# A change to a kernel

A Trainium2 kernel in raw Bass. Each change is traced through the code before it is run; then its result is given, and at the end why.

## The inputs

From the reference program:

~~~python
D_MODEL = 1024
BATCH = 1
SEQ = 256
DEPTH = 2
N_A = DEPTH // 2
N_B = DEPTH - N_A
H_A = 16
NOPE_A = 64
ROPE_A = 32
V_A = 64
Q_LORA = 768
KV_LORA = 256
WIDTH_A = H_A * V_A
QBLOCK = 128
H_B = 16
HD_B = 64
WIDTH_B = H_B * HD_B
MOBA_BLOCK = 256
MOBA_TOPK = 3
QCHUNK = 8
THETA = 10000.0
LN_EPS = 1e-5
RMS_EPS = 1e-6
ALPHA = (2 * DEPTH) ** 0.25
BETA = (8 * DEPTH) ** (-0.25)
DEPTH_2 = 1
EPS = 1e-6
GRID_W = 64
D_MIX = D_MODEL
GLA_HEADS = 4
GLA_DK = 64
GLA_DV = 128
GLA_KEY_WIDTH = GLA_HEADS * GLA_DK
GLA_WIDTH = GLA_HEADS * GLA_DV
GLA_GATE_RANK = 16
GLA_GATE_NORM = 16.0
GLA_CHUNK = 64
ATT_HEADS = 8
ATT_KV_HEADS = 2
ATT_HEAD_DIM = 64
ATT_WIDTH = ATT_HEADS * ATT_HEAD_DIM
ATT_KV_WIDTH = ATT_KV_HEADS * ATT_HEAD_DIM
Q_BLOCK = 128
ROPE_THETA = 10000.0
N_GROUPS = 8
EXPERTS_PER_GROUP = 8
N_EXPERTS = N_GROUPS * EXPERTS_PER_GROUP
TOP_K = 2
D_EXPERT = 512
MOE_BLOCK = 128
D_IN = 2336
_drawn_inputs = setup_inputs
def setup_inputs(seed=0):
    out = dict(first_inputs(seed))
    for name, value in second_inputs(seed + 1).items():
        if name != "x":
            out[name + "_2"] = value
    return out
def setup_inputs(seed=0):
    import zlib
    import numpy as np
    out = dict(_drawn_inputs(seed))
    spreads = {}
    factors = {'mla_q_norm': 8.0,
     'mla_kv_norm': 8.0,
     'gla_up_fwd_bias_2': 3.324,
     'gla_up_bwd_bias_2': 2.951,
     'gla_out_gain_2': 6.815,
     'q_norm_gain_2': 3.028,
     'k_norm_gain_2': 4.171,
     'att_out_gain_2': 3.177,
     'norm2_gain_2': 2.891,
     'b_group_2': 6.954,
     'b_expert_2': 8.0,
     'final_gain_2': 2.834}
    for name, (base, spread) in spreads.items():
        noise = np.random.default_rng([zlib.crc32(name.encode()), seed]).standard_normal(out[name].shape)
        drawn = base * np.exp(spread * noise) if base else spread * noise
        out[name] = __import__('jax').numpy.asarray(drawn.astype(out[name].dtype))
    for name, factor in factors.items():
        out[name] = (out[name] * factor).astype(out[name].dtype)
    return out
~~~

## The kernel

This version passes the check below. Parts that the changes do not touch are left out, as marked.

~~~python
from contextlib import ExitStack
import numpy as np
import concourse.bass as bass
from concourse import mybir
ALU = mybir.AluOpType
ACT = mybir.ActivationFunctionType
AX = mybir.AxisListType
F32 = mybir.dt.float32
BF16 = mybir.dt.bfloat16
I32 = mybir.dt.int32
P = 128
D = 1024
SEQ = 256
TILES = SEQ // P
KD = D // P
H = 16
NOPE, ROPE, VD = 64, 32, 64
QKD = NOPE + ROPE
Q_LORA, KV_LORA = 768, 256
HD = 64
# ... lines 21 to 24 left out
RMS_EPS = 1e-6
GH, GDK, GDV = 4, 64, 128
GW = GH * GDK
CHUNK = 64
NCHUNK = SEQ // CHUNK
QH, KVH = 8, 2
# ... lines 31 to 41 left out
BLOCKS = (
    [("mla_w_in", 8, a, n) for a, n in ((0, 512), (512, 512), (1024, 416), (1440, 320), (1760, 320))]
    + [("mla_w_uq", 6, 384 * b, 384) for b in range(4)]
    + [("mla_w_ukv", 2, 0, 2048)]
    + [("mla_w_o", 8, 512 * b, 512) for b in range(2)]
# ... lines 47 to 53 stand in the diff
for _name, _n, _tile_outer in (("mla_w_in", 5, 0), ("mla_w_uq", 4, 0), ("mla_w_ukv", 4, 0), ("mla_w_o", 2, 1),
                               ("moba_w_kv", 4, 0), ("moba_w_in", 4, 0), ("moba_w_o", 2, 1),
                               ("w_in_2", 5, 0), ("w_out_2", 2, 1)):
# ... lines 57 to 60 left out
JOB = {job: n for n, job in enumerate(JOBS)}
# ... lines 62 to 66 left out
KV_ORDER = [(way, step) for step in range(SEQ // 64 - 1) for way in range(2)]
# ... lines 68 to 75 left out
GAIN_Q, GAIN_N1, GAIN_MIX, GAIN_ROWS = 0, 8, 16, 24
# ... lines 77 to 95 left out
    src, dst = i[:, None], i[None, :]
# ... lines 97 to 113 left out
def const_layout():
    at, out = 0, {}
# ... lines 116 to 119 left out
def build(nc, t):
    where, const_cols = const_layout()
    with ExitStack() as ctx:
        def sb(name, shape, dt=F32):
            return ctx.enter_context(nc.sbuf_tensor(name, shape, dt))
        def sem(name):
            return ctx.enter_context(nc.semaphore(name))
        bank = [ctx.enter_context(nc.psum_tensor(f"bank{i}", [P, 512], F32)) for i in range(8)]
        proj_bank = bank[0:2]
        tr_bank = bank[2:4]
        score_bank = [bank[4], bank[5], bank[0], bank[1]]
        out_bank = bank[6:8]
        ring = sb("ring", [P, RING, SLOT])
        consts = sb("consts", [P, const_cols])
        res = sb("res", [P, TILES, D])
        xt = sb("xt", [P, KD, SEQ])
        gate = sb("gate", [P, TILES, D])
        wide = sb("wide", [P, TILES, D])
        val = sb("val", [P, TILES, D])
        qk = sb("qk", [P, 8192])
        stage = sb("stage", [P, 4, 512])
        probs = sb("probs", [P, 4, 256])
# ... lines 142 to 148 stand in the diff
        causal_b = sb("causal_b", [P, P], BF16)
        var = sb("var", [P, RSQRT_COLS])
# ... lines 151 to 158 left out
        def const(name):
            a, n = where[name]
            return consts[:, a:a + n]
        ident = const("ident")
        q_t, k_t = qk[:, 0:4096], qk[:, 4096:8192]
        q_a = q_t.rearrange("p (h s) -> p h s", h=H)
        k_a = k_t.rearrange("p (h s) -> p h s", h=H)
# ... lines 166 to 168 left out
        q_g = qk[:, 0:1024].rearrange("p (h s) -> p h s", h=QH // 2)
        k_g = qk[:, 1024:1536].rearrange("p (h s) -> p h s", h=KVH)
        exp_q = qk[:, 1536:2560].rearrange("p (d a s) -> p d a s", d=2, a=2)
        exp_k = qk[:, 2560:3584].rearrange("p (d a s) -> p d a s", d=2, a=2)
        exp_b = qk[:, 3584:4608].rearrange("p (d a s) -> p d a s", d=2, a=2)
        q_in = qk[:, 4608:5632].rearrange("p (d a s) -> p d a s", d=2, a=2)
        k_out = qk[:, 5632:6656].rearrange("p (t d n) -> p t d n", t=2, d=2)
        gla_t = qk[:, 6656:7680].rearrange("p (c s) -> p c s", c=4)
        z_t = qk[:, 7680:7936]
        gla_qk = stage[:, 0:2, :]
        decay = stage[:, 2:4, :]
        state = xt.rearrange("p c s -> p (c s)").rearrange("p (n a e) -> p n a e", n=4, a=2)
        state_b = val[:, :, 512:1024].rearrange("p t (a e) -> p t a e", a=2)
        att_q = gate[:, :, 512:1024]
        att_kv = sb("att_kv", [P, TILES, 256])
        key2 = probs_t
        z_in = sb("z_in", [P, TILES, 32])
# ... lines 186 to 198 left out
        g_exp = small[:, 200:216]
        ratio = small[:, 216:218]
# ... lines 201 to 206 stand in the diff
        row_landed = sem("row_landed")
        small_landed = sem("small_landed")
# ... lines 209 to 212 left out
        proj_in_sbuf = sem("proj_in_sbuf")
        tr_in_psum = sem("tr_in_psum")
        tr_in_sbuf = sem("tr_in_sbuf")
# ... lines 216 to 229 left out
        res_ready = sem("res_ready")
        ln_used = sem("ln_used")
        normed_ready = sem("normed_ready")
# ... lines 233 to 235 left out
        decay_ready = sem("decay_ready")
        cum_in_psum = sem("cum_in_psum")
        cum_exp = sem("cum_exp")
        gla_operands = sem("gla_operands")
        kv_in_psum = sem("kv_in_psum")
        state_ready = sem("state_ready")
        gla_scores = sem("gla_scores")
        gla_masked = sem("gla_masked")
        gla_intra = sem("gla_intra")
        gla_inter = sem("gla_inter")
        gla_copied = sem("gla_copied")
# ... lines 247 to 273 left out
        out_ready = sem("out_ready")
        out_stored = sem("out_stored")
# ... lines 276 to 284 stand in the diff
        UNITS_G = QH * TILES
        UNIT0 = {"a": 0, "b": UNITS_A, "g": UNITS_A + UNITS_B}
        OUT0 = {"a": 0, "b": 4, "g": 8}
        def state_of(way, step):
            n = 3 * way + step
            return state[:, n] if n < 4 else state_b[:, n - 4]
        def keys_of(kind, tile):
# ... lines 292 to 299 stand in the diff
                    sp.wait_ge(proj_in_psum, LAST_JOB[b - RING] + 1)
                w = t[name]
# ... lines 302 to 307 stand in the diff
                for k, name in ((0, "w_gate_2"), (1, "w_up_2")):
                    src = t[name][0, bass.ds(e, 1)].rearrange("e (p c) f -> p (e c f)", c=KD)
                    sp.dma_start(ring[:, base + k, :], src).then_inc(gate_up_landed[parity], 16)
                waits(1)
                src = t["w_down_2"][0, bass.ds(e, 1)].rearrange("e (j p) n -> p (e j) n", p=P)
                sp.dma_start(ring[:, base + 2, :].rearrange("p (j n) -> p j n", j=4), src).then_inc(
                    down_landed[parity], 16)
            def front_done(parity):
                def waits(k):
                    slots = (3 * parity, 3 * parity + 1) if k == 0 else (3 * parity + 2,)
                    last = max(b for b in range(len(BLOCKS)) if b % RING in slots)
                    sp.wait_ge(proj_in_psum, LAST_JOB[last] + 1)
                return waits
            def expert_used(before):
                def waits(k):
                    sp.wait_ge(hidden_in_psum if k == 0 else down_in_psum, before)
# ... lines 324 to 355 left out
        def _(act):
# ... lines 357 to 372 left out
            def start_job(job):
                act.wait_ge(proj_in_psum, JOB[job] + 1)
                return proj_bank[JOB[job] % 2]
# ... lines 376 to 379 left out
            def link(ins):
                chain[0] += 1
                ins.then_inc(act_chain, 1)
                act.wait_ge(act_chain, chain[0])
            for tile in range(TILES):
                src = start_job(("mla_w_in", 0, tile))
# ... lines 386 to 388 left out
                src = start_job(("mla_w_in", 1, tile))
# ... lines 390 to 394 left out
                src = start_job(("mla_w_in", 2, tile))
# ... lines 396 to 399 left out
                    src = start_job(("mla_w_in", b, tile))
# ... lines 401 to 445 left out
                    src = start_job(("moba_w_kv", 2 + b, tile))
                    nc.scalar.copy(val[:, tile, 512 * b:512 * b + 512], src[:]).then_inc(proj_in_sbuf, 1)
            drain_heads("moba_w_in", SCALE_B, TR["k_b"] + 4)
            for b in range(2):
                for tile in range(TILES):
                    src = start_job(("moba_w_in", 2 + b, tile))
                    nc.scalar.activation(gate[:, tile, 512 * b:512 * b + 512], src[:], ACT.Silu).then_inc(
# ... lines 453 to 457 left out
            for k, (w, b) in enumerate((("gla_up_fwd_2", "gla_up_fwd_bias_2"), ("gla_up_bwd_2", "gla_up_bwd_bias_2"))):
                act.dma_start(up_w[16 * k:16 * k + 16, GW * k:GW * k + GW], t[w][0]).then_inc(up_landed, 16)
                act.dma_start(up_w[32:33, GW * k:GW * k + GW], t[b]).then_inc(up_landed, 16)
            def stream_squares(first):
                for tile in range(TILES):
                    act.wait_ge(res_ready, first + tile + 1)
                    squares(res[:, tile, :], 16 + first + tile).then_inc(sumsq_done, 1)
                    act.wait_ge(sumsq_done, first + tile + 1)
            act.wait_ge(ln_used, 2)
# ... lines 467 to 486 stand in the diff
                act.wait_ge(decay_in_psum, 2)
                log = probs[:, 2 * tile:2 * tile + 2, :].rearrange("p a b -> p (a b)")
# ... lines 489 to 506 stand in the diff
            for src, a, n in ((t["w_group_2"], 0, NG), (t["w_expert_2"], NG, NE)):
                act.dma_start(router_w[:, :, a:a + n], src[0].rearrange("(p c) n -> p c n", c=KD)).then_inc(
# ... lines 509 to 512 left out
            nc.scalar.copy(small[:, 0:144], proj_bank[0][:, 0:144]).then_inc(proj_in_sbuf, 1)
            act.wait_ge(mask_ready, 1)
            nc.scalar.activation(g_exp, g_diff, ACT.Exp).then_inc(gates_exp, 1)
            act.wait_ge(mask_ready, 2)
            nc.scalar.activation(ratio, top_diff, ACT.Exp).then_inc(gates_exp, 1)
            def expert_rounds(rounds, base):
                with act.Fori(0, rounds) as r:
                    for half in range(2):
                        act.wait_ge(picked_in_psum, 2 * (base + r) + (half + 1))
                        nc.scalar.copy(picked[:, 4 * half:4 * half + 4, :],
                                       bank[half][:].rearrange("p (c s) -> p c s", c=4)).then_inc(picked_ready, 1)
# ... lines 524 to 538 left out
        def _(dve):
            chain = [0]
            def link(ins):
                chain[0] += 1
                ins.then_inc(dve_chain, 1)
                dve.wait_ge(dve_chain, chain[0])
            def rsqrt(name):
                n, a, w = RSQRT[name]
                dve.wait_ge(rsqrt_done, n + 1)
                return rstd[:, a:a + w]
            def ask(name, ins):
                ins.then_inc(rsqrt_asked, 1)
            def variances(name):
                n, a, w = RSQRT[name]
                return var[:, a:a + w]
            tr = [0]
            def drain(dst, gain=None, rows=P, width=512):
                n = tr[0]
                dve.wait_ge(tr_in_psum, n + 1)
                src = tr_bank[n % 2][0:rows, 0:width]
                src = src.rearrange("p (c s) -> p c s", s=P)
                if gain is None:
                    ins = nc.vector.tensor_copy(dst, src)
                else:
                    blocks = width // P
                    ins = nc.vector.tensor_tensor(dst, src, gain.rearrange("p (c a) -> p c a", a=1).to_broadcast(
                        [P, blocks, P]), ALU.mult)
                ins.then_inc(tr_in_sbuf, 1)
                tr[0] += 1
            def drain_xt(gains=None, tiles=range(TILES)):
                for tile in tiles:
# ... lines 570 to 575 stand in the diff
            dve.wait_ge(small_landed, 64)
            for k in range(2):
                g = head_gain[:, HD * k:HD * k + HD]
                pairs = g.rearrange("p (d two) -> p d two", two=2)
                scale = HD ** -0.5 if k == 0 else 1.0
                for tile in range(TILES):
                    at = slice(HD * tile, HD * tile + HD)
                    cos, sin = const("cos_g")[:, at], const("sin_g")[:, at].rearrange("p (d two) -> p d two", two=2)
                    nc.vector.scalar_tensor_tensor(rope_g[:, 2 * k, at], cos, scale, g, ALU.mult, ALU.mult)
                    for x in range(2):
                        dst = rope_g[:, 2 * k + 1, at].rearrange("p (d two) -> p d two", two=2)[:, :, x]
# ... lines 587 to 597 stand in the diff
            ss = small[:, 0:6].rearrange("p (t n) -> p t n", n=3)
            link(nc.vector.tensor_tensor(small[:, 6:8], ss[:, :, 0], ss[:, :, 1], ALU.add))
# ... lines 600 to 607 left out
            dve.wait_ge(proj_in_sbuf, JOB["mla_w_in", 2, 1] + 1)
            def rope_a(x, heads, tile, out):
                half = ROPE // 2
# ... lines 611 to 620 left out
                return nc.vector.tensor_tensor(out, c, s, ALU.add)
            key_rope = small[:, 64:64 + TILES * ROPE].rearrange("p (t d) -> p t d", t=TILES)
# ... lines 623 to 628 stand in the diff
                dve.wait_ge(proj_in_sbuf, JOB["mla_w_uq", b, tile] + 1)
                x = stage[:, n % 4, 0:4 * QKD].rearrange("p (h d) -> p h d", h=4)[:, :, NOPE:QKD]
                rope_a(x, 4, tile, x).then_inc(heads_roped, 1)
                dve.wait_ge(heads_roped, n + 1)
            def heads_out(dst, n, per, rows):
                b, tile = n // TILES, n % TILES
                drain(dst[0:rows, per * b:per * b + per, tile * P:tile * P + P], rows=rows, width=per * P)
# ... lines 636 to 645 left out
            for n in range(8):
                heads_out(k_a, n, 4, QKD)
# ... lines 648 to 660 stand in the diff
                        drain(probs_t[:, m % 2, 0:keys].rearrange("p (c s) -> p c s", s=P), width=keys)
                    m = u - depth - 1
                    if m >= 0 and (m // TILES) % 8 == 7:
                        group, tile = m // (8 * TILES), m % TILES
                        first = UNIT0[kind] + group * 8 * TILES + tile
                        sums = row_sum[:, first:first + 8 * TILES].rearrange("p (h t) -> p h t", t=TILES)[:, :, 0] \
                            if tile == 0 else row_sum[:, first - 1:first - 1 + 8 * TILES].rearrange(
                                "p (h t) -> p h t", t=TILES)[:, :, 1]
                        inv = inverse[:, 8 * tile:8 * tile + 8]
                        dve.wait_ge(probs_done, UNIT0[kind] + m + 1)
                        link(nc.vector.reciprocal(inv, sums))
                        dve.wait_ge(out_in_psum, OUT0[kind] + group * TILES + tile + 1)
                        dst = out_of(tile, group)
                        link_out = nc.vector.tensor_tensor(
                            dst.rearrange("p (h d) -> p h d", h=8),
                            out_bank[tile][:].rearrange("p (h d) -> p h d", h=8),
                            inv.rearrange("p (h a) -> p h a", a=1).to_broadcast([P, 8, HD]), ALU.mult)
                        link_out.then_inc(out_drained, 1)
                        dve.wait_ge(out_drained, OUT0[kind] + group * TILES + tile + 1)
                        if kind != "g":
                            g = gate[:, tile, 512 * group:512 * group + 512]
                            nc.vector.tensor_tensor(dst, dst, g, ALU.mult).then_inc(mixed_ready, 1)
# ... lines 683 to 750 left out
            drain_xt()
            nc.vector.memset(up_w, 0.0).then_inc(up_zeroed, 1)
            post_norm(1, "moba_w_o")
            def rms_of_stream(name, first_ready):
                for tile in range(TILES):
# ... lines 756 to 759 left out
                    yield tile, rsqrt(rs)
            for tile, r in rms_of_stream("norm1", 2):
# ... lines 762 to 769 stand in the diff
            for tile in range(TILES):
                dve.wait_ge(decay_log, tile + 1)
# ... lines 772 to 778 stand in the diff
                nc.vector.tensor_tensor(tmp[:, tile, 0:512], q, q, ALU.mult)
                link(nc.vector.tensor_tensor(tmp[:, tile, 512:640], k, k, ALU.mult))
                link(nc.vector.tensor_reduce(v[:, 10 * tile:10 * tile + 10],
                                             tmp[:, tile, 0:640].rearrange("p (h d) -> p h d", h=10), AX.X, ALU.add))
            ask("qk", nc.vector.tensor_scalar(v, v, 1 / HD, RMS_EPS, ALU.mult, ALU.add))
            r = rsqrt("qk")
            for tile in range(TILES):
                at = slice(HD * tile, HD * tile + HD)
# ... lines 787 to 791 left out
                for kv in range(KVH):
                    last = nc.vector.tensor_copy(
                        key2[:, tile, 128 * kv:128 * kv + 128].rearrange("p (c d) -> p c d", c=2),
                        att_kv[:, tile, HD * kv:HD * kv + HD].rearrange("p (c d) -> p c d", c=1).to_broadcast(
# ... lines 796 to 804 stand in the diff
                nc.vector.tensor_tensor(q_in[:, way, :, at], exp_b[:, way, :, at], gla_t[:, 0:2, at], ALU.mult)
                nc.vector.tensor_tensor(exp_q[:, way, :, at], exp_q[:, way, :, at], gla_t[:, 0:2, at], ALU.mult)
# ... lines 807 to 816 stand in the diff
                    nc.vector.tensor_copy(dst, src).then_inc(state_ready, 1)
                else:
                    last_token = CHUNK * chunk + (CHUNK - 1 if way == 0 else 0)
                    dve.wait_ge(state_ready, n - 1)
# ... lines 821 to 824 left out
                    last.then_inc(state_ready, 1)
            for tile in range(TILES):
                for way in range(2):
                    mask = const("cum_fwd" if way == 0 else "cum_bwd")[:, P:2 * P].bitcast(I32)
                    for odd in range(2):
                        dve.wait_ge(gla_scores, 4 * tile + 2 * way + odd + 1)
# ... lines 831 to 837 stand in the diff
                dve.wait_ge(gla_copied, tile + 1)
                dve.wait_ge(gla_inter, tile + 1)
                for odd in range(2):
                    o = wide[:, tile, 0:512].rearrange("p (a o e) -> p a o e", a=2, o=2)[:, :, odd, :]
                    last = nc.vector.tensor_tensor(o, o, out_bank[odd][:, 0:256].rearrange("p (a e) -> p a e", a=2),
# ... lines 843 to 862 stand in the diff
                                             ALU.mult))
                link(nc.vector.tensor_reduce(v[:, tile:tile + 1], tmp[:, tile, 0:512], AX.X, ALU.add))
# ... lines 865 to 869 left out
            drain_xt(GAIN_MIX)
            for tile in range(TILES):
                dve.wait_ge(proj_in_sbuf, JOB["w_out_2", 1, tile] + 1)
                nc.vector.tensor_tensor(res[:, tile, :], res[:, tile, :], wide[:, tile, :], ALU.add).then_inc(
# ... lines 874 to 982 left out
            for tile in range(TILES):
                nc.vector.memset(small[:, 150 + tile:151 + tile], 0.0).then_inc(res_ready, 1)
# ... lines 985 to 988 left out
        def _(pe):
            tr = [0]
            def transposes(blocks):
                n = tr[0]
                if n >= 2:
                    pe.wait_ge(tr_in_sbuf, n - 1)
                for i, x in enumerate(blocks):
                    rows, cols = x.shape[0], x.shape[-1]
                    last = nc.tensor.transpose(tr_bank[n % 2][0:cols, P * i:P * i + rows], x, ident[0:rows, 0:rows])
                last.then_inc(tr_in_psum, 1)
                tr[0] += 1
# ... lines 1000 to 1006 stand in the diff
                _, kc, _, width = BLOCKS[b]
                w = ring[:, b % RING, 0:kc * width].rearrange("p (c n) -> p c n", c=kc)
                if name == "mla_w_ukv":
                    w = w[:, :, 512 * part:512 * part + 512]
                    width = 512
                if b not in landed:
                    landed.add(b)
                    pe.wait_ge(block_landed[b % RING], 16 * (b // RING + 1))
                if n >= 2:
# ... lines 1016 to 1021 stand in the diff
            def xt_ready():
                pe.wait_ge(tr_in_sbuf, tr[0])
            def attention(kind, units, depth, scores, values):
                for u in range(units + depth + 1):
                    if u < units:
                        n = UNIT0[kind] + u
                        h, tile = u // TILES, u % TILES
                        keys = keys_of(kind, tile)
                        if u >= 4:
                            pe.wait_ge(probs_done, n - 3)
                        lhs, rhs = scores(h, tile, keys)
                        causal = kind != "g"
                        last = nc.tensor.matmul(score_bank[u % 4][:, 0:keys], lhs, rhs, start=True, stop=not causal)
                        if causal:
                            last = nc.tensor.matmul(score_bank[u % 4][:, keys - P:keys], ident_b[:], causal_b[:],
                                                    start=False, stop=True)
                        last.then_inc(scores_in_psum, 1)
                    m = u - depth
                    if 0 <= m < units:
                        pe.wait_ge(probs_done, UNIT0[kind] + m + 1)
                        transposes([probs[:, m % 4, P * k:P * k + P] for k in range(keys_of(kind, m % TILES) // P)])
                    m = u - depth - 1
                    if m >= 0:
                        h, tile = m // TILES, m % TILES
                        group = h // 8
                        pe.wait_ge(tr_in_sbuf, TR["att_" + kind] + m + 1)
                        if h % 8 == 0 and group:
                            pe.wait_ge(out_drained, OUT0[kind] + tile + 1)
                        blocks = keys_of(kind, tile) // P
                        for k in range(blocks):
                            last = nc.tensor.matmul(out_bank[tile][:, HD * (h % 8):HD * (h % 8) + HD],
                                                    probs_t[:, m % 2, P * k:P * k + P], values(h, k),
# ... lines 1054 to 1068 stand in the diff
                pe.wait_ge(latents_normed, tile + 1)
                for half in range(2):
# ... lines 1071 to 1088 left out
            pe.wait_ge(proj_in_sbuf, JOB["mla_w_ukv", 3, 1] + 1)
# ... lines 1090 to 1095 left out
            def output_projection(name, mixed_before):
                for tile in range(TILES):
                    for half in range(2):
                        pe.wait_ge(mixed_ready, mixed_before + 2 * half + tile + 1)
                        transpose_rows(wide, tile, half)
                xt_ready()
                for tile in range(TILES):
# ... lines 1103 to 1116 stand in the diff
            for n in range(2, 8):
                project(("moba_w_kv", n // TILES, n % TILES))
# ... lines 1119 to 1125 left out
            pe.wait_ge(proj_in_sbuf, JOB["moba_w_in", 3, 1] + 1)
            def scores_b(h, tile, keys):
                at = slice(HD * (h % 2), HD * (h % 2) + HD)
# ... lines 1129 to 1194 stand in the diff
                    pair, odd = h // 2, h % 2
                    rows = slice(GDK * odd, GDK * odd + GDK)
                    for j in range(2):
                        chunk = 2 * tile + j
                        ways = [(0, chunk - 1)] * (chunk > 0) + [(1, NCHUNK - 2 - chunk)] * (chunk < NCHUNK - 1)
                        for k, (way, step) in enumerate(ways):
                            last = nc.tensor.matmul(
                                out_bank[odd][CHUNK * j:CHUNK * j + CHUNK, GDV * pair:GDV * pair + GDV],
                                q_in[rows, way, pair, CHUNK * chunk:CHUNK * chunk + CHUNK],
                                state_of(way, step)[rows, pair, GDV * odd:GDV * odd + GDV],
# ... lines 1205 to 1219 stand in the diff
                return q_g[at, h // 2, tile * P:tile * P + P], k_g[at, h // (QH // KVH), 0:keys]
            attention("g", UNITS_G, 3, scores_g,
# ... lines 1222 to 1318 left out
~~~

## The check

Each version is built for the chip and then run in the instruction-level simulator with its race detector on. The run must end, and the outputs must be finite and agree with the reference within bounds. A version can fail by a data race, a semaphore race, a deadlock, NaN or inf, wrong values, a read of memory that it has not written, or a refusal by the build. The simulator fills memory that was never written with NaN and refuses most reads of bytes that still belong to an earlier tile.

## Change 1, to the kernel above

~~~diff
--- before.py
+++ after.py
@@ -47,7 +47,7 @@
     + [("moba_w_kv", 8, 512 * b, 512) for b in range(4)]
     + [("moba_w_in", 8, 512 * b, 512) for b in range(4)]
     + [("moba_w_o", 8, 512 * b, 512) for b in range(2)]
-    + [("w_in_2", 8, a, n) for a, n in ((0, 512), (512, 512), (1024, 512), (1536, 416), (1952, 384))]
+    + [("w_in_2", 8, a, n) for a, n in ((1536, 416), (1952, 384), (0, 512), (512, 512), (1024, 512))]
     + [("w_out_2", 8, 512 * b, 512) for b in range(2)]
 )
 JOBS = []
@@ -142,7 +142,7 @@
         probs_t = sb("probs_t", [P, 2, 256])
         tmp = sb("tmp", [P, 2, 1024])
         small = sb("small", [P, 512])
-        gain_rows = tmp[0:GAIN_ROWS, 0, 0:P]
+        gain_rows = probs[0:GAIN_ROWS, 0, 0:P]
         head_gain = tmp[:, 1, 0:2 * HD]
         gain_cols = sb("gain_cols", [P, GAIN_ROWS])
         ident_b = sb("ident_b", [P, P], BF16)
@@ -201,6 +201,7 @@
         g_diff = tmp[:, 0, 48:64]
         routed = wide.rearrange("p t (c k) -> p t c k", c=KD)
         x_landed = sem("x_landed")
+        ident_landed = sem("ident_landed")
         consts_landed = sem("consts_landed")
         gains_landed = sem("gains_landed")
         ln_landed = sem("ln_landed")
@@ -276,9 +277,9 @@
         block = ctx.enter_context(nc.Block())
         TR = {}
         count = 0
-        for name, n in (("gains", 1), ("x", 4), ("latents", 4), ("q_a", 8), ("k_a", 8), ("att_a", 32), ("o_a", 4),
+        for name, n in (("x", 4), ("gains", 1), ("latents", 4), ("q_a", 8), ("k_a", 8), ("att_a", 32), ("o_a", 4),
                         ("x1", 4), ("k_b", 4), ("q_b", 4), ("att_b", 32), ("o_b", 4), ("u", 4),
-                        ("gla", 2), ("z", 2), ("gqa_q", 2), ("gqa_k", 2), ("att_g", 16), ("mixed", 4), ("routed", 4)):
+                        ("z", 2), ("gla", 2), ("gqa_q", 2), ("gqa_k", 2), ("att_g", 16), ("mixed", 4), ("routed", 4)):
             TR[name] = count
             count += n
         UNITS_A = UNITS_B = H * TILES
@@ -292,8 +293,8 @@
             return SEQ if kind == "g" else P * (tile + 1)
         @block.sync
         def _(sp):
+            sp.dma_start(consts[:, 0:P], t["consts"][:, 0:P]).then_inc(ident_landed, 16)
             sp.dma_start(res[:], t["x"].rearrange("b (t p) d -> p (b t) d", p=P)).then_inc(x_landed, 16)
-            sp.dma_start(consts[:], t["consts"]).then_inc(consts_landed, 16)
             for b, (name, kc, first, n) in enumerate(BLOCKS):
                 slot = b % RING
                 if b >= RING:
@@ -302,6 +303,8 @@
                 src = (w if name == "moba_w_kv" else w[0])[:, first:first + n].rearrange("(c p) n -> p c n", p=P)
                 dst = ring[:, slot, 0:kc * n].rearrange("p (c n) -> p c n", c=kc)
                 sp.dma_start(dst, src).then_inc(block_landed[slot], 16)
+                if b == 1:
+                    sp.dma_start(consts[:, P:], t["consts"][:, P:]).then_inc(consts_landed, 16)
             def load_expert(e, parity, waits):
                 base = 3 * parity
                 waits(0)
@@ -467,20 +470,10 @@
             stream_squares(2)
             for tile in range(TILES):
                 src = start_job(("w_in_2", 0, tile))
-                nc.scalar.mul(gla_qk[:, tile, 0:GW], src[:, 0:GW], GDK ** -0.5)
-                nc.scalar.copy(gla_qk[:, tile, GW:512], src[:, GW:512]).then_inc(proj_in_sbuf, 1)
-            for tile in range(TILES):
-                src = start_job(("w_in_2", 1, tile))
-                nc.scalar.copy(val[:, tile, 0:512], src[:]).then_inc(proj_in_sbuf, 1)
-            for tile in range(TILES):
-                src = start_job(("w_in_2", 2, tile))
-                nc.scalar.activation(gate[:, tile, 0:512], src[:], ACT.Silu).then_inc(proj_in_sbuf, 1)
-            for tile in range(TILES):
-                src = start_job(("w_in_2", 3, tile))
                 nc.scalar.copy(z_in[:, tile, :], src[:, 0:32])
                 nc.scalar.copy(att_q[:, tile, 0:384], src[:, 32:416]).then_inc(proj_in_sbuf, 1)
             for tile in range(TILES):
-                src = start_job(("w_in_2", 4, tile))
+                src = start_job(("w_in_2", 1, tile))
                 nc.scalar.copy(att_q[:, tile, 384:512], src[:, 0:128])
                 nc.scalar.copy(att_kv[:, tile, :], src[:, 128:384]).then_inc(proj_in_sbuf, 1)
             for tile in range(TILES):
@@ -489,18 +482,29 @@
                 link(nc.scalar.activation(log, out_bank[tile][:], ACT.Abs))
                 link(nc.scalar.activation(log, log, ACT.Exp, scale=-1.0))
                 nc.scalar.activation(log, log, ACT.Ln, bias=const("ones")[:, 0:1]).then_inc(decay_log, 1)
-            for n, (tile, way) in enumerate([(i, j) for i in range(TILES) for j in range(2)]):
-                act.wait_ge(cum_in_psum, n + 1)
-                cum = score_bank[n % 2][:].rearrange("p (a m s) -> p a m s", a=2, m=2)
+            for tile in range(TILES):
+                src = start_job(("w_in_2", 2, tile))
+                nc.scalar.mul(gla_qk[:, tile, 0:GW], src[:, 0:GW], GDK ** -0.5)
+                nc.scalar.copy(gla_qk[:, tile, GW:512], src[:, GW:512]).then_inc(proj_in_sbuf, 1)
+            for tile in range(TILES):
                 at = slice(tile * P, tile * P + P)
-                nc.scalar.activation(exp_q[:, way, :, at], cum[:, :, 0, :], ACT.Exp, scale=1 / 16)
-                nc.scalar.activation(exp_k[:, way, :, at], cum[:, :, 0, :], ACT.Exp, scale=-1 / 16)
-                nc.scalar.activation(exp_b[:, way, :, at], cum[:, :, 1, :], ACT.Exp, scale=1 / 16)
-                nc.scalar.activation(k_out[:, tile, way, :], score_bank[2 + n % 2][:, 0:GW], ACT.Exp,
-                                     scale=1 / 16).then_inc(cum_exp, 1)
+                for way in range(2):
+                    n = 2 * tile + way
+                    act.wait_ge(cum_in_psum, n + 1)
+                    cum = score_bank[n % 2][:].rearrange("p (a m s) -> p a m s", a=2, m=2)
+                    nc.scalar.activation(exp_q[:, way, :, at], cum[:, :, 0, :], ACT.Exp, scale=1 / 16)
+                    nc.scalar.activation(exp_k[:, way, :, at], cum[:, :, 0, :], ACT.Exp, scale=-1 / 16)
+                    nc.scalar.activation(exp_b[:, way, :, at], cum[:, :, 1, :], ACT.Exp, scale=1 / 16)
+                    nc.scalar.activation(k_out[:, tile, way, :], out_bank[n % 2][:, 0:GW], ACT.Exp,
+                                         scale=1 / 16).then_inc(cum_exp, 1)
+                src = start_job(("w_in_2", 3, tile))
+                nc.scalar.copy(val[:, tile, 0:512], src[:]).then_inc(proj_in_sbuf, 1)
+            for tile in range(TILES):
+                src = start_job(("w_in_2", 4, tile))
+                nc.scalar.activation(gate[:, tile, 0:512], src[:], ACT.Silu).then_inc(proj_in_sbuf, 1)
             for tile in range(TILES):
                 act.wait_ge(gla_intra, tile + 1)
-                nc.scalar.copy(wide[:, tile, 0:512], score_bank[1][:]).then_inc(gla_copied, 1)
+                nc.scalar.copy(wide[:, tile, 0:512], proj_bank[tile][:]).then_inc(gla_copied, 1)
             softmax_units("g", UNITS_G)
             load_row(norm2_row, t["norm2_gain_2"][0], row_landed)
             load_row(final_row, t["final_gain_2"], row_landed)
@@ -570,6 +574,10 @@
                     for half in range(2):
                         g = None if gains is None else gain_cols[:, gains + 4 * half:gains + 4 * half + 4]
                         drain(xt[:, 4 * half:4 * half + 4, tile * P:tile * P + P], g)
+            drain_xt()
+            dve.wait_ge(tr_in_psum, TR["gains"] + 1)
+            nc.vector.tensor_copy(gain_cols[:], tr_bank[0][:, 0:GAIN_ROWS]).then_inc(tr_in_sbuf, 1)
+            tr[0] += 1
             dve.wait_ge(consts_landed, 16)
             nc.vector.tensor_copy(ident_b[:], ident)
             nc.vector.tensor_copy(causal_b[:], const("causal")).then_inc(masks_cast, 1)
@@ -587,11 +595,6 @@
                         last = nc.vector.scalar_tensor_tensor(dst, sin[:, :, x], scale, pairs[:, :, 1 - x],
                                                               ALU.mult, ALU.mult)
             link(last)
-            dve.wait_ge(tr_in_psum, 1)
-            nc.vector.tensor_copy(gain_cols[:], tr_bank[0][:, 0:GAIN_ROWS]).then_inc(tr_in_sbuf, 1)
-            tr[0] += 1
-            dve.wait_ge(tr_in_sbuf, 1)
-            drain_xt()
             dve.wait_ge(sumsq_done, 2)
             dve.wait_ge(proj_in_sbuf, JOB["mla_w_in", 1, 1] + 1)
             v = variances("mla").rearrange("p (t n) -> p t n", n=2)
@@ -623,6 +626,7 @@
             for tile in range(TILES):
                 x = z_in[:, tile, :].rearrange("p (h d) -> p h d", h=1)
                 link(rope_a(x, 1, tile, key_rope[:, tile:tile + 1, :]))
+            dve.wait_ge(tr_in_sbuf, TR["gains"] + 1)
             drain_xt(GAIN_Q)
             def q_a_rope(n):
                 b, tile = n // TILES, n % TILES
@@ -648,13 +652,15 @@
             row_sum = small[:, 256:256 + 80]
             neg_max = small[:, 336:336 + 80]
             inverse = small[:, 416:416 + 80]
-            def attention(kind, units, depth, out_of):
+            def attention(kind, units, depth, out_of, beside=()):
                 for u in range(units + depth + 1):
                     if u < units:
                         n = UNIT0[kind] + u
                         dve.wait_ge(scores_in_psum, n + 1)
                         nc.vector.tensor_reduce(neg_max[:, n:n + 1], score_bank[u % 4][:, 0:keys_of(kind, u % TILES)],
                                                 AX.X, ALU.max, negate=True).then_inc(max_done, 1)
+                    if u in beside:
+                        beside[u]()
                     m = u - depth
                     if 0 <= m < units:
                         keys = keys_of(kind, m % TILES)
@@ -762,8 +768,6 @@
                 nc.vector.tensor_scalar(wide[:, tile, :], res[:, tile, :], r, None, ALU.mult).then_inc(normed_ready, 1)
                 drain_xt(GAIN_N1, [tile])
             nc.vector.memset(masked, 0.0)
-            for tile in range(TILES):
-                drain(gla_t[:, :, tile * P:tile * P + P])
             nc.vector.memset(z_t[32:33, :], 1.0)
             for tile in range(TILES):
                 drain(z_t[0:32, tile * P:tile * P + P].rearrange("p (c s) -> p c s", s=P), rows=32, width=P)
@@ -772,7 +776,7 @@
                 nc.vector.scalar_tensor_tensor(decay[:, tile, :], out_bank[tile][:], 0.0,
                                                probs[:, 2 * tile:2 * tile + 2, :].rearrange("p a b -> p (a b)"),
                                                ALU.min, ALU.subtract).then_inc(decay_ready, 1)
-            dve.wait_ge(proj_in_sbuf, JOB["w_in_2", 4, 1] + 1)
+            dve.wait_ge(proj_in_sbuf, JOB["w_in_2", 1, 1] + 1)
             v = variances("qk")
             for tile in range(TILES):
                 q, k = att_q[:, tile, :], att_kv[:, tile, 0:128]
@@ -796,9 +800,7 @@
                             [P, 2, HD]))
                 last.then_inc(gqa_ready, 1)
             for tile in range(TILES):
-                drain(q_g[:, :, tile * P:tile * P + P])
-            for tile in range(TILES):
-                drain(k_g[:, :, tile * P:tile * P + P], width=2 * P)
+                drain(gla_t[:, :, tile * P:tile * P + P])
             for n, (tile, way) in enumerate([(i, j) for i in range(TILES) for j in range(2)]):
                 at = slice(tile * P, tile * P + P)
                 dve.wait_ge(cum_exp, n + 1)
@@ -807,10 +809,14 @@
                 nc.vector.tensor_tensor(exp_k[:, way, :, at], exp_k[:, way, :, at], gla_t[:, 2:4, at], ALU.mult)
                 nc.vector.tensor_tensor(k_out[:, tile, way, :], k_out[:, tile, way, :], gla_qk[:, tile, GW:512],
                                         ALU.mult).then_inc(gla_operands, 1)
+            for tile in range(TILES):
+                drain(q_g[:, :, tile * P:tile * P + P])
+            for tile in range(TILES):
+                drain(k_g[:, :, tile * P:tile * P + P], width=2 * P)
             dve.wait_ge(gla_operands, 4)
             for n, (way, step) in enumerate(KV_ORDER):
                 chunk = step if way == 0 else NCHUNK - 1 - step
-                src = score_bank[2 + chunk % 2][:].rearrange("p (a e) -> p a e", a=2)
+                src = score_bank[chunk % 2][:].rearrange("p (a e) -> p a e", a=2)
                 dst = state_of(way, step)
                 dve.wait_ge(kv_in_psum, n + 1)
                 if step == 0:
@@ -831,7 +837,7 @@
                         if tile:
                             dve.wait_ge(gla_intra, tile)
                         dst = masked[:, way, :].rearrange("p (a o s) -> p a o s", a=2, o=2)[:, :, odd, :]
-                        src = score_bank[2 + odd][:, 0:2 * P].rearrange("p (a s) -> p a s", a=2)
+                        src = score_bank[odd][:, 0:2 * P].rearrange("p (a s) -> p a s", a=2)
                         for pair in range(2):
                             last = nc.vector.copy_predicated(dst[:, pair, :], mask, src[:, pair, :])
                         last.then_inc(gla_masked, 1)
@@ -843,20 +849,23 @@
                                                    ALU.add)
                 last.then_inc(gla_summed, 1)
             dve.wait_ge(gla_summed, 2)
-            v = variances("gla")
-            for tile in range(TILES):
-                link(nc.vector.tensor_tensor(tmp[:, tile, 0:512], wide[:, tile, 0:512], wide[:, tile, 0:512], ALU.mult))
-                link(nc.vector.tensor_reduce(v[:, 4 * tile:4 * tile + 4],
-                                             tmp[:, tile, 0:512].rearrange("p (h d) -> p h d", h=4), AX.X, ALU.add))
-            ask("gla", nc.vector.tensor_scalar(v, v, 1 / GDV, RMS_EPS, ALU.mult, ALU.add))
-            r = rsqrt("gla")
-            for tile in range(TILES):
+            def gla_variances():
+                v = variances("gla")
+                for tile in range(TILES):
+                    o = wide[:, tile, 0:512]
+                    link(nc.vector.tensor_tensor(tmp[:, tile, 0:512], o, o, ALU.mult))
+                    link(nc.vector.tensor_reduce(v[:, 4 * tile:4 * tile + 4],
+                                                 tmp[:, tile, 0:512].rearrange("p (h d) -> p h d", h=4), AX.X, ALU.add))
+                ask("gla", nc.vector.tensor_scalar(v, v, 1 / GDV, RMS_EPS, ALU.mult, ALU.add))
+            def gla_scaled(tile):
+                r = rsqrt("gla")
                 o = wide[:, tile, 0:512].rearrange("p (h d) -> p h d", h=4)
                 link(nc.vector.tensor_tensor(o, o, r[:, 4 * tile:4 * tile + 4].rearrange(
                     "p (h a) -> p h a", a=1).to_broadcast([P, 4, GDV]), ALU.mult))
                 link(nc.vector.tensor_tensor(wide[:, tile, 0:512], wide[:, tile, 0:512], gate[:, tile, 0:512],
                                              ALU.mult))
-            attention("g", UNITS_G, 3, lambda tile, group: wide[:, tile, 512:1024])
+            attention("g", UNITS_G, 3, lambda tile, group: wide[:, tile, 512:1024],
+                      {5: gla_variances, 8: lambda: gla_scaled(0), 11: lambda: gla_scaled(1)})
             v = variances("att")
             for tile in range(TILES):
                 link(nc.vector.tensor_tensor(tmp[:, tile, 0:512], wide[:, tile, 512:1024], wide[:, tile, 512:1024],
@@ -1000,7 +1009,7 @@
             def transpose_rows(src, tile, half):
                 transposes([src[:, tile, P * c:P * c + P] for c in range(4 * half, 4 * half + 4)])
             landed = set()
-            def project(job, chunks=None):
+            def project(job, between=()):
                 n = JOB[job]
                 name, part, tile = job
                 b = block_of(job)
@@ -1016,6 +1025,8 @@
                     pe.wait_ge(proj_in_sbuf, n - 1)
                 first = 6 if name == "mla_w_ukv" else 0
                 for c in range(kc):
+                    if c in between:
+                        between[c]()
                     last = nc.tensor.matmul(proj_bank[n % 2][:, 0:width], xt[:, first + c, tile * P:tile * P + P],
                                             w[:, c, :], start=(c == 0), stop=(c == kc - 1))
                 last.then_inc(proj_in_psum, 1)
@@ -1054,15 +1065,18 @@
                                                     start=(k == 0), stop=(k == blocks - 1))
                         if h % 8 == 7:
                             last.then_inc(out_in_psum, 1)
-            pe.wait_ge(consts_landed, 16)
+            def first_jobs(name, src, ready):
+                for tile in range(TILES):
+                    pe.wait_ge(*ready(tile))
+                    for half in range(2):
+                        transpose_rows(src, tile, half)
+                    xt_ready()
+                    project((name, 0, tile))
+            pe.wait_ge(ident_landed, 16)
+            first_jobs("mla_w_in", res, lambda tile: (x_landed, 16))
             pe.wait_ge(gains_landed, 128)
             transposes([gain_rows])
-            pe.wait_ge(x_landed, 16)
-            for tile in range(TILES):
-                for half in range(2):
-                    transpose_rows(res, tile, half)
-            xt_ready()
-            for b in range(5):
+            for b in range(1, 5):
                 for tile in range(TILES):
                     project(("mla_w_in", b, tile))
             for tile in range(TILES):
@@ -1103,14 +1117,7 @@
                     for b in range(2):
                         project((name, b, tile))
             output_projection("mla_w_o", 0)
-            def first_jobs(name, src, ready, before):
-                for tile in range(TILES):
-                    pe.wait_ge(ready, before + tile + 1)
-                    for half in range(2):
-                        transpose_rows(src, tile, half)
-                    xt_ready()
-                    project((name, 0, tile))
-            first_jobs("moba_w_kv", res, res_ready, 0)
+            first_jobs("moba_w_kv", res, lambda tile: (res_ready, tile + 1))
             def heads_back(n, roped):
                 pe.wait_ge(heads_roped, roped + n + 1)
                 transposes(staged_heads(n, P))
@@ -1129,66 +1136,81 @@
                 return q_b[at, h // 2, tile * P:tile * P + P], k_b[at, h // 2, 0:keys]
             attention("b", UNITS_B, 3, scores_b, values_ab)
             output_projection("moba_w_o", 4)
-            first_jobs("w_in_2", wide, normed_ready, 0)
-            for n in range(2, 10):
-                project(("w_in_2", n // TILES, n % TILES))
-                if n == 3:
-                    for tile in range(TILES):
-                        pe.wait_ge(proj_in_sbuf, JOB["w_in_2", 0, tile] + 1)
-                        transposes([gla_qk[:, tile, P * c:P * c + P] for c in range(4)])
-                if n == 8:
-                    for tile in range(TILES):
-                        pe.wait_ge(proj_in_sbuf, JOB["w_in_2", 3, tile] + 1)
-                        transposes([z_in[:, tile, :]])
+            first_jobs("w_in_2", wide, lambda tile: (normed_ready, tile + 1))
+            project(("w_in_2", 1, 0))
+            project(("w_in_2", 1, 1))
+            for tile in range(TILES):
+                pe.wait_ge(proj_in_sbuf, JOB["w_in_2", 0, tile] + 1)
+                transposes([z_in[:, tile, :]])
             xt_ready()
             pe.wait_ge(up_landed, 64)
             for tile in range(TILES):
                 nc.tensor.matmul(out_bank[tile][:], z_t[0:33, tile * P:tile * P + P], up_w, start=True,
                                  stop=True).then_inc(decay_in_psum, 1)
-            for n, (tile, way) in enumerate([(i, j) for i in range(TILES) for j in range(2)]):
-                pe.wait_ge(decay_ready, tile + 1)
-                if n == 0:
-                    pe.wait_ge(proj_in_sbuf, JOB["w_in_2", 4, 1] + 1)
-                if n >= 2:
-                    pe.wait_ge(cum_exp, n - 1)
+            project(("w_in_2", 2, 0))
+            project(("w_in_2", 2, 1))
+            def cumulate(n):
+                tile, way = n // 2, n % 2
+                if n < 2:
+                    pe.wait_ge(decay_ready, n + 1)
+                if n == 2:
+                    pe.wait_ge(cum_exp, 2)
                 name = "fwd" if way == 0 else "bwd"
                 for pair in range(2):
                     nc.tensor.matmul(score_bank[n % 2][:, 256 * pair:256 * pair + 256],
                                      decay[:, tile, GW * way + P * pair:GW * way + P * pair + P],
                                      const("cum_" + name), start=True, stop=True)
-                nc.tensor.matmul(score_bank[2 + n % 2][:, 0:GW], const("rest_" + name),
+                nc.tensor.matmul(out_bank[n % 2][:, 0:GW], const("rest_" + name),
                                  decay[:, tile, GW * way:GW * way + GW], start=True, stop=True).then_inc(
                     cum_in_psum, 1)
+            cumulate(0)
+            cumulate(1)
+            for tile in range(TILES):
+                pe.wait_ge(proj_in_sbuf, JOB["w_in_2", 2, tile] + 1)
+                transposes([gla_qk[:, tile, P * c:P * c + P] for c in range(4)])
+            project(("w_in_2", 3, 0))
+            cumulate(2)
+            cumulate(3)
+            project(("w_in_2", 3, 1))
             for tile in range(TILES):
                 pe.wait_ge(gqa_ready, tile + 1)
                 transposes([att_q[:, tile, P * c:P * c + P] for c in range(4)])
             for tile in range(TILES):
                 transposes([key2[:, tile, P * c:P * c + P] for c in range(KVH)])
-            pe.wait_ge(gla_operands, 4)
-            for n, (way, step) in enumerate(KV_ORDER):
+            def chunk_sums(n):
+                way, step = KV_ORDER[n]
                 chunk = step if way == 0 else NCHUNK - 1 - step
                 tile, rows = chunk // 2, slice(CHUNK * (chunk % 2), CHUNK * (chunk % 2) + CHUNK)
+                if n == 0:
+                    pe.wait_ge(gla_operands, 4)
+                    pe.wait_ge(proj_in_sbuf, JOB["w_in_2", 3, 1] + 1)
                 if n >= 2:
                     pe.wait_ge(state_ready, n)
                 for pair in range(2):
-                    last = nc.tensor.matmul(score_bank[2 + chunk % 2][:, 256 * pair:256 * pair + 256],
+                    last = nc.tensor.matmul(score_bank[chunk % 2][:, 256 * pair:256 * pair + 256],
                                             k_out[rows, tile, way, P * pair:P * pair + P],
                                             val[rows, tile, 256 * pair:256 * pair + 256], start=True, stop=True)
                 last.then_inc(kv_in_psum, 1)
-            pe.wait_ge(state_ready, len(KV_ORDER))
-            for tile in range(TILES):
+            def chunk_scores(j):
+                tile, way, odd = j // 4, j // 2 % 2, j % 2
                 at = slice(tile * P, tile * P + P)
-                for way in range(2):
-                    for odd in range(2):
-                        j = 4 * tile + 2 * way + odd
-                        rows = slice(GDK * odd, GDK * odd + GDK)
-                        if j >= 2:
-                            pe.wait_ge(gla_masked, j - 1)
-                        for pair in range(2):
-                            last = nc.tensor.matmul(score_bank[2 + odd][:, P * pair:P * pair + P],
-                                                    exp_k[rows, way, pair, at], exp_q[rows, way, pair, at],
-                                                    start=True, stop=True)
-                        last.then_inc(gla_scores, 1)
+                rows = slice(GDK * odd, GDK * odd + GDK)
+                if j == 0:
+                    pe.wait_ge(state_ready, len(KV_ORDER))
+                if j >= 2:
+                    pe.wait_ge(gla_masked, j - 1)
+                for pair in range(2):
+                    last = nc.tensor.matmul(score_bank[odd][:, P * pair:P * pair + P], exp_k[rows, way, pair, at],
+                                            exp_q[rows, way, pair, at], start=True, stop=True)
+                last.then_inc(gla_scores, 1)
+            project(("w_in_2", 4, 0), {c: (lambda n=n: (chunk_sums(n), chunk_sums(n + 1)))
+                                       for c, n in ((1, 0), (4, 2), (7, 4))})
+            project(("w_in_2", 4, 1), {c: (lambda j=j: (chunk_scores(j), chunk_scores(j + 1)))
+                                       for c, j in ((3, 0), (6, 2))})
+            for tile in range(TILES):
+                if tile:
+                    for j in range(4, 8):
+                        chunk_scores(j)
                 if tile:
                     pe.wait_ge(gla_summed, tile)
                 for h in range(GH):
@@ -1205,15 +1227,15 @@
                                 start=(k == 0), stop=(k == len(ways) - 1))
                 last.then_inc(gla_inter, 1)
                 pe.wait_ge(gla_masked, 4 * tile + 4)
-                if tile:
-                    pe.wait_ge(gla_copied, tile)
+                pe.wait_ge(proj_in_sbuf, JOB["w_in_2", 4, tile] + 1)
                 for h in range(GH):
                     for way in range(2):
-                        last = nc.tensor.matmul(score_bank[1][:, GDV * h:GDV * h + GDV],
+                        last = nc.tensor.matmul(proj_bank[tile][:, GDV * h:GDV * h + GDV],
                                                 masked[:, way, P * h:P * h + P],
                                                 val[:, tile, GDV * h:GDV * h + GDV],
                                                 start=(way == 0), stop=(way == 1))
                 last.then_inc(gla_intra, 1)
+            pe.wait_ge(gla_copied, 2)
             pe.wait_ge(gla_summed, 2)
             def scores_g(h, tile, keys):
                 at = slice(HD * (h % 2), HD * (h % 2) + HD)
~~~

### Trace

1. Hunks in order.
- `BLOCKS`: `w_in_2` parts become 0 (z, att_q), 1 (att_q, att_kv), 2 (gla_qk), 3 (val), 4 (gate).
- `gain_rows` moves from `tmp` to `probs[0:24, 0, 0:P]`.
- New `ident_landed`; `TR` puts x before gains, z before gla.
- SP: consts split into `[:, 0:P]` and `[:, P:]` (after block 1).
- ACT: drains reordered; `k_out` read from `out_bank[n % 2]`; GLA copy from `proj_bank[tile]`.
- DVE: `drain_xt()` first, gains copy second; new gains wait; `beside` hook; drains reordered; chunk banks become `score_bank[0:2]`; GLA norm moved into attention g.
- PE: `between` hook, `first_jobs` for `mla_w_in`, `cumulate`, `chunk_sums`, `chunk_scores`, intra into `proj_bank[tile]`, new waits.

Banks: `score_bank` = 4, 5, 0, 1; `out_bank` = 6, 7; `proj_bank` = 0, 1. JOBS before `w_in_2`: 10+8+8+4+8+8+4 = 50 if each part has two tiles (lines left out). Job (p, tile) is 50+2p+tile and uses bank `tile`.

2. Start. PE waits only on `ident_landed` before using `ident`. The layout lines are left out; the `0:P` split presumes ident comes first. Transposes: x is n = 0..3, gains is n = 4, in `tr_bank[0]`. DVE waits `tr_in_psum >= 5` and reads `tr_bank[0]`, which matches. PE lost its `consts_landed` wait. Its `cum_`/`rest_` reads follow `decay_ready`, raised by DVE after `dve.wait_ge(consts_landed, 16)`. ACT's `const("ones")` follows `decay_in_psum`, downstream of DVE drains. Each semaphore has one DMA. Closed.

3. `gain_rows` in `probs`. The loads are left out and use the name. PE reads it after `gains_landed >= 128`. The first softmax write to `probs` follows score matmuls that PE issues after later `tr_in_sbuf` waits, which cover drain 4. `gain_cols` is first read in `drain_xt(GAIN_Q)`, behind the added `tr_in_sbuf >= TR["gains"] + 1`.

4. Transpose order. PE: u, z, gla, gqa_q, gqa_k. DVE drains: u, z, gla_t, q_g, k_g. Both agree with `TR`.

5. Cycle in the GLA front? PE order: projects 52, 53; z transposes; decay matmuls; 54, 55; cumulate 0, 1; gla transposes; 56; cumulate 2, 3; 57. ACT order: drains 50–53, decay logs, drains 54, 55, exps n = 0, 1, drain 56, exps 2, 3, drain 57, 58, 59.
- Project 54 needs drain 52 and project 56 needs drain 54; ACT reaches both with earlier PE work only.
- Cumulate 2 needs `cum_exp >= 2`, fed by cumulate 0 and 1.
- The gqa_q transposes (gla+2, gla+3) need the gla drains, which DVE runs after `gqa_ready`.
- The gqa_k transposes need the q_g drains, which follow the operand loop. That loop needs `cum_exp >= 4`, which ACT reaches after drain 56.

Every wait points backward.

6. `out_bank` reuse. Cumulate 0 overwrites bank 6 after `decay_ready >= 1`; cumulate 1 overwrites bank 7 after `decay_ready >= 2`. DVE's read comes after `decay_log`, so ACT's Abs read is done as well. Cumulate 2 and 3 reuse banks 4, 6 and 5, 7 behind the single `cum_exp >= 2`, which covers both n = 0 and 1. Could ACT's Abs read of bank 7 meet DVE's read of it? `decay_log >= 2` orders them. The inter matmuls into 6 and 7 follow `gla_operands >= 4`, hence `cum_exp >= 4`.

7. `gla_qk` in `stage[:, 0:2]` and `decay` in `stage[:, 2:4]` are disjoint. DVE reads `gla_qk[:, tile, GW:512]` after the gla_t drains, whose transposes waited `JOB["w_in_2", 2, tile] + 1`. That increment sits on the last of ACT's two writes, as before.

8. Does the state update overwrite `xt` under a running projection? `state` is `xt` flattened to 2048 columns, split n=4, so `state[:, n]` covers 512 columns, which is xt chunks 2n and 2n+1, both token tiles. `KV_ORDER` = (0,0), (1,0), (0,1), (1,1), (0,2), (1,2). `state_of` index `3*way+step` gives 0, 3, 1, 4, 2, 5. Indices 0..3 are `xt`; 4 and 5 are `val[:, :, 512:1024]`. Before the change the chunk sums followed all ten projections. Now `chunk_sums(0)` and `chunk_sums(1)` run inside project (4, 0), before c = 1.

9. Running project (4, 0) by hand.
- c = 0 reads `xt[:, 0, 0:128]`.
- The hook at c = 1 raises `kv_in_psum` to 1, then 2.
- DVE, past `gla_operands >= 4`, waits `kv_in_psum >= 1` and runs `nc.vector.tensor_copy(dst, src)` with `dst = state[:, 0]`, which is chunks 0 and 1.
- PE meanwhile issues c = 1, `matmul(..., xt[:, 1, 0:128], w[:, 1, :])`, with no wait, and DVE waits on nothing this matmul raises.

The Trainium skill, "Trainium Architecture — The Big Picture", states that engines synchronize only through semaphores and that unsynchronized access to the same memory is a hazard. DVE's write and PE's read of `xt[:, 1, 0:128]` are unordered whatever the timing. No printed line redefines `state`.

10. The damage continues. At c = 4, `chunk_sums(2)` waits `state_ready >= 2` and `chunk_sums(3)` waits `>= 3`. So chunks 0, 1, 6, 7, 2, 3 hold GLA state before c = 6 and c = 7 read chunks 6 and 7. Project (4, 1) then reads overwritten chunks for tile 1. The gate values become finite but wrong, a fault met later than the race in step 9.

11. Chunk banks. Chunks for n = 0..5 are 0, 3, 1, 2, 2, 1, so banks are 4, 5, 5, 4, 4, 5. n = 2 reuses bank 5 after `state_ready >= 2`, n = 3 bank 4 after 3, n = 4 bank 4 after 4, n = 5 bank 5 after 5. Each wait covers the previous reader. The open projection group is in bank 0 or 1, so no `start=True` clears its bits. `val` is covered by `JOB["w_in_2", 3, 1] + 1`.

12. Chunk scores and intra. j = 0 waits `state_ready >= 6`. j = 4 waits `gla_masked >= 3`; DVE's tile-1 masks wait `gla_intra >= 1`, raised in the tile-0 trip. Intra writes `proj_bank[tile]` after drain 58+tile. The removed `gla_copied >= tile` guarded a shared bank that is now split by tile. Attention g scores in banks 0 and 1 follow the added `gla_copied >= 2`. These hold.

13. `beside` hooks. They touch `wide[:, tile, 0:512]`, `tmp` and `gate[:, tile, 0:512]`; attention writes columns 512:1024. `gla_summed >= 2` implies `gla_copied`, which ACT raises after both gate drains. The engine that answers `rsqrt_asked` is left out.

14. Weighing. The unordered DVE write into `state[:, 0]` against PE's read of `xt[:, 1, 0:128]` exists on every schedule and is met first, during project (4, 0). Wrong gate values follow only at the final comparison. No deadlock, semaphore fault or illegal operand appears earlier in the printed lines. The run is expected to stop on a data race in SBUF.

Verdict before the run: it fails with a data race (chance of passing: 2 in 100).

### Result

The version failed with a data race.

~~~text
RaceCondition: Single-core race (core 0)
READ(qk) without proper synchronization with prior op WRITE(qk) which is DVE instruction #375, but this READ is only synchronized with DVE instructions through #372.
Prior Instruction I-1642 : DVE TensorCopy wait:S[tr_in_psum]>=116 out=[dt.float32@qk_set+6656:[[8192, 128], [256, 4], [1, 128]]] in=[dt.float32@bank3_set:[[512, 128], [1, 512]]]  update:S[tr_in_sbuf]++1
Current Instruction I-1646 : DVE TensorTensor wait:S[cum_exp]>=1 out=[dt.float32@qk_set+4608:[[8192, 128], [256, 2], [1, 128]]] in=[dt.float32@qk_set+3584:[[8192, 128], [256, 2], [1, 128]], dt.float32@qk_set+6656:[[8192, 128], [256, 2], [1, 128]]] op=AluOpType.mult 
~~~

## Trying a fix

The message's prior write, I-1642 (DVE #375), waits `tr_in_psum` >= 116: the tile-0 `gla_t` drain, since `TR["gla"]` is 115. The current read, I-1646, is the first `q_in` product; its `cum_exp` >= 1 orders ACT, and DVE is known only through #372. The change moved the `gla_t` drains directly before this loop, losing the waits that stood between. The repair needs `tr_in_sbuf` >= `TR["gla"]` + 2 there; waiting once after both drains covers every product. The other moved drains feed PE behind later semaphores. Step 9's separate race would follow: `state` aliases `xt`, which project (4, 0) still reads. `tmp` has the same 2048 columns and is idle in the printed lines from `gla_operands` >= 4 until `gla_variances`, so `state` moves there, keeping the overlap.

~~~diff
--- before.py
+++ after.py
@@ -178,5 +178,5 @@
         gla_qk = stage[:, 0:2, :]
         decay = stage[:, 2:4, :]
-        state = xt.rearrange("p c s -> p (c s)").rearrange("p (n a e) -> p n a e", n=4, a=2)
+        state = tmp.rearrange("p c s -> p (c s)").rearrange("p (n a e) -> p n a e", n=4, a=2)
         state_b = val[:, :, 512:1024].rearrange("p t (a e) -> p t a e", a=2)
         att_q = gate[:, :, 512:1024]
@@ -802,4 +802,5 @@
             for tile in range(TILES):
                 drain(gla_t[:, :, tile * P:tile * P + P])
+            dve.wait_ge(tr_in_sbuf, TR["gla"] + 2)
             for n, (tile, way) in enumerate([(i, j) for i in range(TILES) for j in range(2)]):
                 at = slice(tile * P, tile * P + P)
~~~

The wait is met by the two preceding drains, so it cannot deadlock, and it covers both tiles. `state` in `tmp` no longer touches projection inputs; earlier DVE uses of `tmp` end before `gla_operands` >= 4, and `gla_variances` overwrites it only after both `gla_inter` waits. No space is added. The main risk is a left-out view or scratch use of `tmp` within that span, likely absent, or another hidden missing wait. A pass is likelier than not. Chance of passing: 82 in 100.

The patched version passed the check.

The patched version passed in the simulator; it was not run on a chip. The `tr_in_sbuf` wait cures the reported race. It asks for more than the first two trips need: they read only tile 0 of `gla_t` but also wait for the tile-1 drain, where a wait per tile inside the loop would do. Moving `state` to `tmp` keeps the chunk sums inside the projection, but its need was not tested alone. That left-out lines leave `tmp` free was a guess.

## Why change 1 failed

The Trainium skill, "VectorE: DVE Perf Modes", states that a read-after-write between consecutive VectorE ops without a semaphore can read stale data on trn2. One intervening op removed this in measurement, and the tile-1 drain stands between here, so harm on a chip is unclear. Before the change, the `link` calls of the `"qk"` variances, on `dve_chain`, came after the `gla_t` drains and ordered them.

The trace in hindsight. The verdict, a data race, was right, but it was reached through another race than the one reported. Steps 8–10 traced `state` over `xt`; the patched version removes that alias too, but the failing run stopped earlier, so that race was not seen. Step 14 is false in "is met first, during project (4, 0)": the state copy follows `dve.wait_ge(gla_operands, 4)`, after the operand loop where DVE raced. Step 4 listed the drain order and step 7 placed the `gla_t` drains before DVE's reads, but neither checked DVE's own read of `gla_t` against them. Step 1 assumed job counts and step 2 the consts layout from left-out lines; the pass is consistent with both.

To carry over. When a drain or copy is moved next to its first reader on the same engine, check that a wait still orders the reader after the writer. It may be on the writer's own semaphore, on that of a later compute instruction of the same engine, or on a chain through other engines. Here the `link` calls that used to sit between them gave such a wait, and the move put the drains after them.
